# A change to a kernel

A Trainium2 kernel in Tile. Each change is traced through the code before it is run; then its result is given, and at the end why.

## The inputs

From the reference program:

~~~python
D_MODEL = 1024
BATCH = 1
SEQ = 256
DEPTH = 2
CTX_LEN = 256
GRID_W = 64
HEAD_DIM = 64
N_Q_HEADS = 4
N_KV_HEADS = 2
Q_PER_KV = N_Q_HEADS // N_KV_HEADS
Q_W = N_Q_HEADS * HEAD_DIM
KV_W = N_KV_HEADS * HEAD_DIM
FOURIER_GROUPS = 4
FOURIER_GROUP_W = 64
F_W = FOURIER_GROUPS * FOURIER_GROUP_W
N_BRANCH = 4
BRANCH_W = 256
IN_W = 3 * (Q_W + 2 * KV_W) + F_W + N_BRANCH * D_MODEL
Q_BLOCK = 128
WINDOW = 128
NA_KH_MAX = 8
NA_KW = 16
ROPE_THETA = 10000.0
N_EXPERTS = 16
EXPERT_FF = 1024
EC_CAPACITY = 2
N_MOD = 6
DN_ALPHA = (2 * DEPTH) ** 0.25
DN_BETA = (8 * DEPTH) ** -0.25
LN_EPS = 1e-6
RMS_EPS = 1e-6
NEG_INF = -1e30
kernel_name = "hybrid_gated_mixers_ec_moe_dit"
_drawn_inputs = setup_inputs
def setup_inputs(seed: int = 0) -> dict:
    key = jax.random.key(seed)
    ks = jax.random.split(key, 22)
    L, D, E, F = DEPTH, D_MODEL, N_EXPERTS, EXPERT_FF
    def nrm(k, shape, s):
        return jax.random.normal(k, shape, jnp.float32) * s
    return {
        "x": nrm(ks[0], (BATCH, SEQ, D), 1.0),
        "c": nrm(ks[1], (BATCH, D), 1.0),
        "ctx": nrm(ks[2], (BATCH, CTX_LEN, D), 1.0),
        "c_ctx": nrm(ks[3], (D,), 1.0),
        "w_mod": nrm(ks[4], (L, D, N_MOD * D), 0.5 * D ** -0.5),
        "b_mod": nrm(ks[5], (L, N_MOD * D), 0.02),
        "w_in": nrm(ks[6], (L, D, IN_W), D ** -0.5),
        "qk_gain": 1.0 + nrm(ks[7], (L, 2, HEAD_DIM), 0.1),
        "sink_logit": nrm(ks[8], (L, N_Q_HEADS), 0.5),
        "na_rpb": nrm(ks[9], (L, N_Q_HEADS, 2 * NA_KH_MAX - 1, 2 * NA_KW - 1), 0.5),
        "w_branch": nrm(ks[10], (L, N_BRANCH, BRANCH_W, D), DN_BETA * BRANCH_W ** -0.5),
        "w_out": nrm(ks[11], (L, D, D), DN_BETA * D ** -0.5),
        "ln1_g": 1.0 + nrm(ks[12], (L, D), 0.1),
        "ln1_b": nrm(ks[13], (L, D), 0.02),
        "w_router": nrm(ks[14], (L, D, E), D ** -0.5),
        "w_gate": nrm(ks[15], (L, E, D, F), D ** -0.5),
        "w_up": nrm(ks[16], (L, E, D, F), D ** -0.5),
        "w_down": nrm(ks[17], (L, E, F, D), DN_BETA * F ** -0.5),
        "ln2_g": 1.0 + nrm(ks[18], (L, D), 0.1),
        "ln2_b": nrm(ks[19], (L, D), 0.02),
    }
def setup_inputs(seed=0):
    import zlib
    import numpy as np
    out = dict(_drawn_inputs(seed))
    spreads = {}
    factors = {'ctx': 8.0,
     'c_ctx': 4.642,
     'b_mod': 8.0,
     'qk_gain': 8.0,
     'sink_logit': 171.72,
     'na_rpb': 8.0}
    for name, (base, spread) in spreads.items():
        noise = np.random.default_rng([zlib.crc32(name.encode()), seed]).standard_normal(out[name].shape)
        drawn = base * np.exp(spread * noise) if base else spread * noise
        out[name] = __import__('jax').numpy.asarray(drawn.astype(out[name].dtype))
    for name, factor in factors.items():
        out[name] = (out[name] * factor).astype(out[name].dtype)
    return out
~~~

## The kernel

This version passes the check below. Parts that the changes do not touch are left out, as marked.

~~~python
import math
from collections import deque
from contextlib import ExitStack, contextmanager
import concourse.bass as bass
import concourse.tile as tile
from concourse import mybir
from concourse._compat import with_exitstack
F32 = mybir.dt.float32
F32R = mybir.dt.float32r
AF = mybir.ActivationFunctionType
OP = mybir.AluOpType
AX = mybir.AxisListType.X
PSUM = bass.MemoryType.PSUM
D = 1024
S = 256
L = 2
NE = 16
CAP = 32
FF = 1024
NA = 2 * 8 - 1
NB = 2 * 16 - 1
ALPHA = (2 * L) ** 0.25
EPS = 1e-6
GATE0 = 1792
MIX = {"a": (0, 512), "f": (512, 256), "c": (768, 512), "d": (1280, 512)}
BR = {"a": 0, "f": 1, "c": 2, "d": 3}
CONST_COLS = {}
_o = 0
for _n, _w in (("cs", 1024), ("cc", 128), ("sc", 128), ("cos", 128), ("sin", 128),
               ("win", 256), ("nam", 64), ("tri", 128), ("flip", 128), ("iota", 32)):
    CONST_COLS[_n] = (_o, _o + _w)
    _o += _w
N_CONST = _o
def constants():
# ... lines 35 to 46 left out
    for g in range(2):
        s = slice(g * 64, g * 64 + 64)
        cc[s, s] = np.cos(a64) * norm
        sc[s, s] = -np.sin(a64) * norm
# ... lines 51 to 67 left out
    blocks["flip"] = (p[:, None] // 64 * 64 + 63 - p[:, None] % 64 == p[None, :]).astype(f4)
    blocks["iota"] = np.broadcast_to(np.arange(1, 33), (128, 32))
    out = np.empty((128, N_CONST), f4)
    for n, (a, b) in CONST_COLS.items():
        out[:, a:b] = blocks[n]
    sel = (p[:, None] % 32 == np.arange(16)[None, :]).astype(f4)
    return out, np.concatenate([np.eye(128, dtype=f4), sel], 1)
@with_exitstack
def trunk(ctx: ExitStack, tc: tile.TileContext, x, c, ctx_in, c_ctx, w_mod, b_mod, w_in, qk_gain,
          sink_logit, na_rpb, w_branch, w_out, ln1_g, ln1_b, w_router, w_gate, w_up, w_down,
          ln2_g, ln2_b, consts, ident_in, out):
    nc = tc.nc
    V, A, G, T = nc.vector, nc.scalar, nc.gpsimd, nc.tensor
    ctx.enter_context(tc.manual_schedule(engines={mybir.EngineType.SP, mybir.EngineType.Pool}))
    one = ctx.enter_context(tc.tile_pool(name="one", bufs=1))
    pool = ctx.enter_context(tc.tile_pool(name="pool", bufs=1))
    psum = ctx.enter_context(tc.tile_pool(name="psum", bufs=1, space=PSUM))
    N_RAW, N_W8, N_T2 = 4, 8, 7
    N4 = {"b4": 10, "p": 2, "pt": 2}
    def raw_t(shape):
        return pool.tile(shape, F32, name="raw", tag="raw", bufs=N_RAW)
    def w8(shape, dt=F32):
        return pool.tile(shape, dt, name="w8", tag="w8", bufs=N_W8)
    def b4(shape, tag="b4", dt=F32):
        return pool.tile(shape, dt, name=tag, tag=tag, bufs=N4[tag])
    def big(shape, tag, dt=F32):
        return pool.tile(shape, dt, name=tag, tag=tag, bufs=1)
    def t2(shape, dt=F32):
        return pool.tile(shape, dt, name="t2", tag="t2", bufs=N_T2)
    def st(shape, dt=F32):
        return pool.tile(shape, dt, name="st", tag="st", bufs=12)
    def ps_mm(shape=(128, 512)):
        return psum.tile(list(shape), F32, name="mm", tag="mm", bufs=4)
    def ps_t(shape=(128, 512)):
        return psum.tile(list(shape), F32, name="pt", tag="pt", bufs=2)
    def ps_s():
        return psum.tile([128, 2, 512], F32, name="ps", tag="ps", bufs=1)
    def bcast_row(ap, n):
        return bass.AP(tensor=ap.tensor, offset=ap.offset, ap=[[0, 128], [1, n]])
    idsel = one.tile([128, 144], F32, name="idsel")
    A.dma_start(idsel, ident_in)
    ident, sel = idsel[:, 0:128], idsel[:, 128:144]
    csrc = one.tile([16, 128], F32, name="csrc")
    nc.sync.dma_start(csrc[0:8], c.rearrange("o (k p) -> (o k) p", p=128))
    nc.sync.dma_start(csrc[8:16], c_ctx.rearrange("(k p) -> k p", p=128))
    cst = one.tile([128, N_CONST], F32, name="cst")
    def const(n):
        a, b = CONST_COLS[n]
        return cst[:, a:b]
    cs_t = const("cs").rearrange("p (t n) -> p t n", t=2)
    cos_t = const("cos").rearrange("p (t n) -> p t n", t=2)
    sin_t = const("sin").rearrange("p (t n) -> p t n", t=2)
    win_t = const("win").rearrange("p (t n) -> p t n", t=2)
    ones = one.tile([128, 128], F32, name="ones")
    V.memset(ones, 1.0)
    neg_half = one.tile([128, 8], F32, name="nhalf")
    V.memset(neg_half, -0.5)
    c_st = one.tile([128, 8, 38], F32, name="c_st")
    V.memset(c_st, 0.0)
    bT, modT, lnT = [], [], []
    for l in range(L):
        bT.append(one.tile([128, 48], F32, name=f"bT{l}"))
        modT.append(one.tile([128, 12, 4, 2], F32, name=f"modT{l}"))
        lnT.append(one.tile([128, 4, 8], F32, name=f"lnT{l}"))
    affp = one.tile([128, 2, 2, 32], F32, name="affp")
    V.memset(affp, 0.0)
    def load_bias(l):
        bsrc = t2([48, 128])
        G.dma_start(bsrc, b_mod[l].rearrange("(k p) -> k p", p=128))
        p = ps_t([128, 48])
        T.transpose(p, bsrc, ident[0:48, 0:48])
        V.tensor_copy(bT[l], p)
        lsrc = t2([32, 128])
        for n, v in enumerate((ln1_g, ln1_b, ln2_g, ln2_b)):
            G.dma_start(lsrc[8 * n:8 * n + 8], v[l].rearrange("(k p) -> k p", p=128))
        p = ps_t([128, 32])
        T.transpose(p, lsrc, ident[0:32, 0:32])
        V.tensor_copy(lnT[l].rearrange("p n k -> p (n k)"), p)
    def silu_c():
        e = t2([16, 128])
        A.activation(e, csrc, AF.Exp, scale=-1.0)
        V.tensor_scalar(e, e, 1.0, None, op0=OP.add)
        V.reciprocal(e, e)
        V.tensor_mul(e, e, csrc)
        p = ps_t([128, 2, 8])
        T.transpose(p.rearrange("p j k -> p (j k)"), e, ident[0:16, 0:16])
        V.tensor_copy(c_st[:, :, 6:8].rearrange("p k j -> p j k"), p)
    RAW = {}
    def mod_raw(l, ch):
        out_ = []
        for hf in range(2):
            def go(t, hf=hf):
                nc.sync.dma_start(t, w_mod[l, hf * 512:hf * 512 + 512, ch * 512:ch * 512 + 512]
                                  .rearrange("(k p) n -> p k n", p=128))
            out_.append((("mod", l, ch, hf), [128, 4, 512], go))
        return out_
    mrows = {}
    def mod_mm(l, ch):
        q = ch % 4
        p = ps_t()
        for r in range(2):
            for g in range(4):
# ... lines 170 to 172 left out
        if q == 0:
            mrows[l, ch // 4] = t2([128, 512])
            V.tensor_copy(mrows[l, ch // 4], p)
        else:
            m = mrows[l, ch // 4]
            V.tensor_tensor(m, m, p, op=OP.add)
    def mod_tr(l, grp):
        p = ps_t([128, 4, 8])
        for g in range(4):
            T.matmul(p[:, g], mrows[l, grp][:, g * 128:g * 128 + 128], sel[:, 0:8], start=True, stop=True)
        mt = modT[l][:, 4 * grp:4 * grp + 4]
        V.tensor_tensor(mt, p.rearrange("p g (q j) -> p q g j", j=2),
                        bT[l][:, grp * 16:grp * 16 + 16].rearrange("p (q g) -> p q g", g=4).unsqueeze(3)
                        .to_broadcast([128, 4, 4, 2]), op=OP.add)
        for ch in (2, 3, 8, 9):
            if ch // 4 == grp:
                V.tensor_scalar(modT[l][:, ch], modT[l][:, ch], 1.0, None, op0=OP.add)
    AB = {}
    def affine(l, half):
        ab = one.tile([128, 2, 8, 2], F32, name=f"ab{l}{half}")
        sh, sc_ = (modT[l][:, 2 * m:2 * m + 2].rearrange("p c g j -> p (c g) j") for m in (3 * half, 3 * half + 1))
        if l == 0 and half == 0:
            V.tensor_copy(ab[:, 0], sc_)
            V.tensor_copy(ab[:, 1], sh)
        else:
            g_, b_ = (lnT[l][:, 0], lnT[l][:, 1]) if half else (lnT[l - 1][:, 2], lnT[l - 1][:, 3])
            V.tensor_tensor(ab[:, 0], sc_, g_.unsqueeze(2).to_broadcast([128, 8, 2]), op=OP.mult)
            V.tensor_tensor(ab[:, 1], sc_, b_.unsqueeze(2).to_broadcast([128, 8, 2]), op=OP.mult)
            V.tensor_tensor(ab[:, 1], ab[:, 1], sh, op=OP.add)
        AB[l, half] = ab
    def mod_a(l, half, kt, j):
        return AB[l, half][:, 0, kt, j:j + 1]
    def mod_b(l, half, kt, j):
        return AB[l, half][:, 1, kt, j:j + 1]
    gbc = {}
    def g_bcast(l, m, j):
        t = b4([128, D])
        gbc[l, m, j] = t
        for n in range(2):
            p = ps_mm()
            for g in range(4):
                T.matmul(p[:, g * 128:g * 128 + 128],
                         modT[l][:, 2 * m + n, g, j:j + 1].to_broadcast([128, 128]), ident,
                         start=True, stop=True)
            A.activation(t[:, n * 512:n * 512 + 512], p, AF.Copy)
    def in_raw(l, m):
        c0, n = MIX[m]
        res = []
        if m == "f":
            def go(t):
                nc.sync.dma_start(t, w_in[l, :, c0:c0 + n].rearrange("(k p) n -> p k n", p=128))
            return [(("in", l, m, 0), [128, 8, 256], go)]
        for hf in range(2):
            def go(t, hf=hf):
                nc.sync.dma_start(t, w_in[l, hf * 512:hf * 512 + 512, c0:c0 + n]
                                  .rearrange("(k p) n -> p k n", p=128))
            res.append((("in", l, m, hf), [128, 4, 512], go))
        return res
    def gate_raw(l, i, dp):
        c0 = GATE0 + i * D + dp * 256
        def go(t):
            nc.sync.dma_start(t, w_in[l, :, c0:c0 + 256].rearrange("(k p) n -> p k n", p=128))
        return (("gate", l, i, dp), [128, 8, 256], go)
    def wb_raw(l, i):
        def go(t):
            nc.sync.dma_start(t, w_branch[l, i].rearrange("(k p) n -> p k n", p=128))
        return (("wb", l, i), [128, 2, D], go)
    def wo_raw(l, n, hf):
        def go(t):
            nc.sync.dma_start(t, w_out[l, hf * 512:hf * 512 + 512, n * 512:n * 512 + 512]
                              .rearrange("(k p) n -> p k n", p=128))
        return (("wo", l, n, hf), [128, 4, 512], go)
    def ex_raw(l, e, kind, q):
        w = {"g": w_gate, "u": w_up, "d": w_down}[kind]
        def go(t):
            nc.sync.dma_start(t, w[l, e, q * 256:q * 256 + 256, :].rearrange("(k p) n -> p k n", p=128))
        return (("ex", l, e, kind, q), [128, 2, D], go)
    def load_h():
        st_["h"] = []
        for t in range(4):
            h = b4([128, D], "pt" if t % 2 else "p")
            src = x[0] if t < 2 else ctx_in[0]
            nc.sync.dma_start(h, src[(t % 2) * 128:(t % 2) * 128 + 128, :])
            st_["h"].append(h)
    events = []
    def ev(fn, raws=(), lead=None):
        events.append((fn, list(raws)))
# ... lines 260 to 262 left out
    def inorder(*engines):
        with ExitStack() as es:
            for e in engines:
                if e in tail:
                    es.enter_context(tc.issue_after(tail[e]))
            start = len(nc.cur_bb.bb.instructions)
            yield
        for i in nc.cur_bb.bb.instructions[start:]:
            if i.engine in engines:
                tail[i.engine] = i
    def split(key, src, alloc):
        shape = list(src.shape)
        hi, lo = alloc(shape), alloc(shape)
        with inorder(mybir.EngineType.Activation):
            A.activation(hi, src, AF.Copy)
        V.tensor_tensor(lo, src, hi.bitcast(F32), op=OP.subtract)
        split_done[key] = (hi, lo)
    def ws(shape):
        return b4(shape, dt=F32R)
    def wbs(shape, dt=F32R):
        return pool.tile(shape, dt, name="wbs", tag="wbs", bufs=4)
    st_ = {}
    def main(fn, *args):
        with inorder(mybir.EngineType.PE):
            return fn(*args)
    def layer(l):
        last = l == L - 1
        NT = 2 if last else 4
        NTOK = NT * 128
        hs = st_.get("h")
        loc = {}
        def ut_alloc():
            loc["uh"] = [w8([128, 4, 512], F32R) for _ in range(2)]
            loc["ul"] = [w8([128, 4, 512], F32R) for _ in range(2)]
# ... lines 297 to 309 left out
        def uh(kt, a, b):
            return loc["uh"][kt // 4][:, kt % 4, a:b]
        def ul(kt, a, b):
            return loc["ul"][kt // 4][:, kt % 4, a:b]
        def small_loads():
            gq = pool.tile([128, 2, 64], F32, name="gq", tag="gq")
            G.dma_start(gq, bass.AP(tensor=qk_gain.tensor, offset=qk_gain.offset + l * 128, ap=[[0, 128], [1, 128]]))
            loc["gq"] = gq
            snk = pool.tile([128, 2, 4], F32, name="snk", tag="snk")
            G.dma_start(snk[:, 0], bass.AP(tensor=sink_logit.tensor, offset=sink_logit.offset + l * 4, ap=[[0, 128], [1, 4]]))
            V.tensor_scalar(snk[:, 1], snk[:, 0], 8.0, None, op0=OP.mult)
            loc["snk"] = snk
            wr = one.tile([128, 8, 32], F32, name="wr", tag="wr")
            G.memset(wr, 0.0)
            G.dma_start(wr[:, :, 0:NE], w_router[l].rearrange("(k p) e -> p k e", p=128))
            loc["wr"] = wr
# ... lines 326 to 363 left out
        def post_alloc(m):
            qk[m] = (big([128, 4, 512], "q8", F32R), big([128, 3, 512], "k8", F32R))
            vv[m] = pool.tile([128, 4, 128], F32, name="v", tag="v", bufs=1)
        def rope(src, t, nh):
            b = t2([128, 6, 64])[:, 0:nh]
            cb = cos_t[:, t].unsqueeze(1).to_broadcast([128, nh, 64])
            s4 = src.rearrange("p h (f b d) -> p h f b d", f=2, b=2)
            b4_ = b.rearrange("p h (f b d) -> p h f b d", f=2, b=2)
            sn = sin_t[:, t].rearrange("p (f b d) -> p f b d", f=2, b=2)
            for blk in range(2):
                V.tensor_tensor(b4_[:, :, :, blk], s4[:, :, :, 1 - blk],
                                sn[:, :, blk].unsqueeze(1).to_broadcast([128, nh, 2, 16]), op=OP.mult)
            V.tensor_tensor(src, src, cb, op=OP.mult)
            V.tensor_tensor(src, src, b, op=OP.add)
# ... lines 378 to 426 left out
        def br_alloc(m):
            br[BR[m]] = w8([128, 2, 2, NTOK], F32R)
        def br_out(m, src, kv, ts):
            hi, lo = br[BR[m]][:, 0, kv, ts], br[BR[m]][:, 1, kv, ts]
            A.activation(hi, src, AF.Copy)
            V.tensor_tensor(lo, src, hi.bitcast(F32), op=OP.subtract)
        def scores(m, u):
            qT, kT = qk[m]
            s = ps_s()
            def qk_mm(dst, h, t, k0, k1):
                kv = h // 2
                r = slice(64 * kv, 64 * kv + 64)
                ts = slice(t * 128, t * 128 + 128)
                T.matmul(dst, qT[:, h, ts], kT[:, kv, k0:k1], start=True, stop=False)
                T.matmul(dst, qT[r, h, ts], kT[r, 2, k0:k1], start=False, stop=True)
            nm, rs = st([128, 8]), st([128, 8])
            P = b4([128, 2, 512], "p")
# ... lines 444 to 488 left out
        def p_tr(m, u):
            P = loc["P", m, u]
# ... lines 491 to 500 left out
            else:
                pt = b4([128, 2, 2, 2, 128], "pt")
                for kt in range(2):
# ... lines 504 to 508 left out
                    dst = pt[:, kt]
                    (A.activation(dst, p, AF.Copy) if kt else V.tensor_copy(dst, p))
            loc["pt", m, u] = pt
        def pv(m, u):
            pt = loc["pt", m, u]
            if u[0] == "lat":
                _, t, kv = u
                o = ps_t([128, 128])
                for kt in range(4):
                    for hh in range(2):
                        T.matmul(o[hh * 64:hh * 64 + 64], vv[m][:, kt, kv * 64:kv * 64 + 64], pt[:, kt, hh],
                                 start=kt == 0, stop=kt == 3)
                br_out(m, o, kv, slice(t * 128, t * 128 + 128))
            else:
                _, t = u
                o = ps_t([128, 2, 128])
                for kv in range(2):
                    for kt in range(2):
                        for hh in range(2):
                            T.matmul(o[hh * 64:hh * 64 + 64, kv], vv[m][:, 2 + kt, kv * 64:kv * 64 + 64],
                                     pt[:, kt, kv, hh], start=kt == 0, stop=kt == 1)
                br_out(m, o, slice(0, 2), slice(t * 128, t * 128 + 128))
        def units():
            us = [("lat", t, kv) for t in range(2) for kv in range(2)]
            if not last:
                us += [("ctx", t) for t in (2, 3)]
            return us
        def fourier_a(s):
            g = loc["g"]
            AS = b4([128, 2, 512])
            for ct in range(2):
                p = ps_t()
                for t in range(2):
                    T.matmul(p, g[:, 2 * s + t, ct * 128:ct * 128 + 128], cs_t[:, t], start=t == 0, stop=t == 1)
                (A.activation(AS[:, ct], p, AF.Copy) if ct else V.tensor_copy(AS[:, ct], p))
            loc["as", s] = AS
        def fourier_b(s):
            AS = loc["as", s]
            o = ps_t([128, 2, 256])
            for ct in range(2):
                T.matmul(o[:, ct], const("cc"), AS[:, ct, 0:256], start=True, stop=False)
                T.matmul(o[:, ct], const("sc"), AS[:, ct, 256:512], start=False, stop=True)
            br_out("f", o, slice(0, 2), slice(s * 256, s * 256 + 256))
        mg = {}
        def gate_mm(i, dt):
            hi, lo = split_done["gate", l, i, dt]
            p = ps_mm([128, NTOK])
            n = 0
            for kt in range(8):
                for ww, uu in ((hi, uh), (lo, uh), (hi, ul)):
                    T.matmul(p, ww[:, kt], uu(kt, 0, NTOK), start=n == 0, stop=n == 23)
                    n += 1
            loc["gp"] = p
        def prod_mm(i, dt):
            hi, lo = split_done["wb", l, i, dt // 2]
            o = (dt % 2) * 128
            p = ps_mm([128, NTOK])
            n = 0
            for k in range(2):
                for ww, j in ((hi, 0), (lo, 0), (hi, 1)):
                    T.matmul(p, ww[:, k, o:o + 128], br[i][:, j, k], start=n == 0, stop=n == 5)
                    n += 1
            return p
        def gate_post(i, dt, gp, pp):
            e = t2([128, NTOK])
            A.activation(e, gp, AF.Tanh, scale=0.5)
            q = 1024 // NTOK
            if i == ORDER[0]:
                if dt % q == 0:
                    mg[dt // q] = b4([128, q, NTOK])
                V.scalar_tensor_tensor(mg[dt // q][:, dt % q], e, 1.0, pp, op0=OP.add, op1=OP.mult)
            else:
                V.scalar_tensor_tensor(e, e, 1.0, pp, op0=OP.add, op1=OP.mult)
                m = mg[dt // q][:, dt % q]
                G.tensor_tensor(m, m, e, op=OP.add)
        def merged_split(hf):
            hi, lo = w8([128, 4, NTOK], F32R), w8([128, 4, NTOK], F32R)
            loc["mh", hf], loc["ml", hf] = hi, lo
            q = 1024 // NTOK
            for k in range(4):
                dt = 4 * hf + k
                src = mg[dt // q][:, dt % q]
                A.activation(hi[:, k], src, AF.Copy, scale=0.5)
                V.scalar_tensor_tensor(lo[:, k], src, 0.5, hi[:, k].bitcast(F32), op0=OP.mult, op1=OP.subtract)
        def ln_rows(key, g_, b_, scale):
            t = (b4([128, D]), b4([128, D]))
            G.dma_start(t[0], bcast_row(g_, D))
            G.dma_start(t[1], bcast_row(b_, D))
            if scale != 1.0:
                for r in t:
                    G.tensor_scalar(r, r, scale, None, op0=OP.mult)
            loc[key] = t
        def residual(dst, z, key):
            g_, b_ = loc[key]
            G.tensor_tensor(dst, z, g_, op=OP.mult)
            G.tensor_tensor(dst, dst, b_, op=OP.add)
        def y_mm(n, t):
            p = ps_mm()
            k = 0
            for kt in range(8):
                hi, lo = split_done["wo", l, n, kt // 4]
                mh, ml = loc["mh", kt // 4][:, kt % 4], loc["ml", kt // 4][:, kt % 4]
                ts = slice(t * 128, t * 128 + 128)
                for aa, bb in ((mh, hi), (mh, lo), (ml, hi)):
                    T.matmul(p, aa[:, ts], bb[:, kt % 4], start=k == 0, stop=k == 23)
                    k += 1
            return p
        def y_post(n, t, p):
            h = st_["h"][t]
            s = slice(n * 512, n * 512 + 512)
            tmp = t2([128, 512])
            V.tensor_tensor(tmp, p, gbc[l, 2, t // 2][:, s], op=OP.mult)
            if l == 0:
                V.scalar_tensor_tensor(h[:, s], h[:, s], ALPHA, tmp, op0=OP.mult, op1=OP.add)
            else:
                V.tensor_tensor(h[:, s], h[:, s], tmp, op=OP.add)
            if n == 0:
                loc["bn", t] = st([128, 2, 6])
            V.bn_stats(loc["bn", t][:, n], h[:, s])
        def ln_stats(bn):
            ag = st([128, 4])
            V.bn_aggr(ag[:, 0:2], bn)
            V.tensor_scalar(ag[:, 2:3], ag[:, 1:2], EPS, None, op0=OP.add)
            G.tensor_tensor(ag[:, 3:4], ag[:, 2:3], neg_half[:, 0:1], op=OP.pow)
            return ag[:, 0:1], ag[:, 3:4]
        def normalise(h, bn):
            mu, rstd = ln_stats(bn)
            V.tensor_scalar(h, h, mu, rstd, op0=OP.subtract, op1=OP.mult)
        NS = NT // 2
        def route(t):
            z = st_["h"][t]
            s = t // 2
            u = b4([128, 8, 128])
            for hf in range(2):
                p = ps_t([128, 4, 128])
                for k in range(4):
                    kt = 4 * hf + k
                    T.transpose(p[:, k], z[:, kt * 128:kt * 128 + 128], ident)
                for k in range(4):
                    kt = 4 * hf + k
                    if k % 2:
                        A.activation(u[:, kt], p[:, k], AF.Identity, scale=mod_a(l, 1, kt, s), bias=mod_b(l, 1, kt, s))
                    else:
                        V.tensor_scalar(u[:, kt], p[:, k], mod_a(l, 1, kt, s), mod_b(l, 1, kt, s),
                                        op0=OP.mult, op1=OP.add)
            p = ps_mm([128, 128])
            for kt in range(8):
                g = kt % 4
                T.matmul(p[g * 32:g * 32 + 32], loc["wr"][:, kt], u[:, kt], start=kt < 4, stop=kt >= 4)
            part = t2([128, 128])
            A.activation(part, p, AF.Copy)
            lg = ps_t([128, NE])
            T.matmul(lg, part, sel, start=True, stop=True)
            sm, e = st([128, 4]), st([128, NE])
            V.tensor_reduce(sm[:, 0:1], lg, axis=AX, op=OP.max, negate=True)
            A.activation(e, lg, AF.Exp, bias=sm[:, 0:1], accum_out=sm[:, 1:2])
            V.reciprocal(sm[:, 2:3], sm[:, 1:2])
            V.tensor_scalar(affp[:, t % 2, s, 0:NE], e, sm[:, 2:3], None, op0=OP.mult)
        def choose():
            p = ps_t([64, 256])
            for t in range(2):
                T.transpose(p[:, t * 128:t * 128 + 128], affp[:, t].rearrange("p s e -> p (s e)"), ident)
            cur = t2([64, 256])
            V.tensor_copy(cur, p)
            m8 = st([64, 8])
            for r in range(CAP // 8):
                V.max(m8, cur)
                V.match_replace(cur, m8, cur, -1.0)
            V.tensor_scalar(cur, cur, -1.0, None, op0=OP.is_equal)
            p = ps_t([128, 2, 64])
            for t in range(2):
                T.transpose(p[:, t], cur[:, t * 128:t * 128 + 128], ident[0:64, 0:64])
            mk = t2([128, 2, 64])
            V.tensor_copy(mk, p)
            p = ps_t([128, 2, 64])
            T.matmul(p[:, 0], const("tri"), mk[:, 0], start=True, stop=True)
            T.matmul(p[:, 1], ones, mk[:, 0], start=True, stop=False)
            T.matmul(p[:, 1], const("tri"), mk[:, 1], start=False, stop=True)
            V.tensor_tensor(mk, p, mk, op=OP.mult)
            loc["mk"] = mk
        W = 32 * NS
        def onehot(gr):
            if gr == 0:
                o = big([128, 2, NE, W], "q8")
                loc["oh"] = [o[:, 0], o[:, 1]]
            es = slice(4 * gr, 4 * gr + 4)
            for t in range(2):
                for s in range(NS):
                    V.tensor_tensor(loc["oh"][t][:, es, s * 32:s * 32 + 32],
                                    loc["mk"][:, t, s * 32 + 4 * gr:s * 32 + 4 * gr + 4].unsqueeze(2)
                                    .to_broadcast([128, 4, 32]),
                                    const("iota").unsqueeze(1).to_broadcast([128, 4, 32]), op=OP.is_equal)
        def gather(gr, hf):
            if hf == 0:
                loc["xs", gr] = [b4([128, 4, 4, W]) for g in range(2)]
            xs = loc["xs", gr]
            e0 = 4 * gr + 2 * hf
            for k4 in range(2):
                p = ps_mm([128, 4, NS, 2, 32])
                for q in range(4):
                    kt = 4 * k4 + q
                    for s in range(NS):
                        for t in range(2):
                            T.matmul(p[:, q, s], st_["h"][2 * s + t][:, kt * 128:kt * 128 + 128],
                                     loc["oh"][t][:, e0:e0 + 2, s * 32:s * 32 + 32],
                                     start=t == 0, stop=t == 1)
                for q in range(4):
                    kt = 4 * k4 + q
                    for s in range(NS):
                        dst = xs[k4][:, q, 2 * hf:2 * hf + 2, s * 32:s * 32 + 32]
                        if (q + s) % 2:
                            A.activation(dst, p[:, q, s], AF.Identity, scale=mod_a(l, 1, kt, s),
                                         bias=mod_b(l, 1, kt, s))
                        else:
                            V.tensor_scalar(dst, p[:, q, s], mod_a(l, 1, kt, s), mod_b(l, 1, kt, s),
                                            op0=OP.mult, op1=OP.add)
        def scat_mat(gr):
            ow = t2([128, NS, 2, 4, 32])
            for s in range(NS):
                for t in range(2):
                    G.tensor_tensor(ow[:, s, t], loc["oh"][t][:, 4 * gr:4 * gr + 4, s * 32:s * 32 + 32],
                                    affp[:, t, s, 4 * gr:4 * gr + 4].unsqueeze(2).to_broadcast([128, 4, 32]),
                                    op=OP.mult)
            p = ps_t([128, NS, 2, 128])
            for s in range(NS):
                for t in range(2):
                    T.transpose(p[:, s, t], ow[:, s, t].rearrange("p e c -> p (e c)"), ident)
            sm = wbs([128, NS, 2, 128], F32)
            A.activation(sm, p, AF.Copy)
            loc["sm", gr] = sm
            y = big([128, NS, D], "k8")
            loc["y", gr] = [y[:, s] for s in range(NS)]
        moe = {}
        def swiglu(n, pg, pu):
            a = t2([n, 512])
            A.activation(a, pg, AF.Tanh, scale=0.5)
            V.scalar_tensor_tensor(a, a, 1.0, pg, op0=OP.add, op1=OP.mult)
            V.scalar_tensor_tensor(a, a, 0.5, pu, op0=OP.mult, op1=OP.mult)
            return a
        def gu0(e):
            xs = loc["xs", e // 4]
            pg, pu = ps_mm(), ps_mm()
            for kt in range(8):
                for kind, p in (("g", pg), ("u", pu)):
                    w = RAW["ex", l, e, kind, kt // 2]
                    for fh in range(2):
                        T.matmul(p[fh * 64:fh * 64 + 64], xs[kt // 4][:, kt % 4, e % 4],
                                 w[:, kt % 2, fh * 512:fh * 512 + 512], start=kt == 0, stop=kt == 7)
            return swiglu(128, pg, pu)
        def down0(e, a):
            p = ps_t([128, 4, 128])
            for q in range(4):
                T.transpose(p[:, q], a[:, q * 128:q * 128 + 128], ident)
            hT = t2([128, 4, 128])
            A.activation(hT, p, AF.Copy)
            pd = ps_mm()
            for f in range(8):
                w = RAW["ex", l, e, "d", f // 2]
# ... lines 767 to 777 left out
        def gu1(e):
            xs = loc["xs", e // 4]
            p = ps_mm()
            for kt in range(8):
                for j, kind in enumerate(("g", "u")):
                    w = RAW["ex", l, e, kind, kt // 2]
                    for fh in range(2):
                        r = j * 64 + fh * 32
                        T.matmul(p[r:r + 32], xs[kt // 4][:, kt % 4, e % 4],
                                 w[:, kt % 2, fh * 512:fh * 512 + 512], start=kt == 0, stop=kt == 7)
            return swiglu(64, p[0:64], p[64:128])
        def down1(e, a):
            p = ps_t([128, 4, 64])
            for q in range(4):
                T.transpose(p[:, q], a[:, q * 128:q * 128 + 128], ident[0:64, 0:64])
            hT = t2([128, 4, 64])
            A.activation(hT, p, AF.Copy)
            pd = ps_mm([128, 256])
            for f in range(8):
                w = RAW["ex", l, e, "d", f // 2]
# ... lines 798 to 802 left out
            for dq in range(4):
                V.tensor_tensor(loc["y", e // 4][0][r:r + 32, dq * 256:dq * 256 + 256], pd[dq * 32:dq * 32 + 32],
                                gbc[l, 5, 0][dq * 32:dq * 32 + 32, dq * 256:dq * 256 + 256], op=OP.mult)
        def scat(gr):
            for s in range(NS):
                for t in range(2):
                    p = ps_s()
                    for dh in range(2):
                        T.matmul(p[:, dh], loc["sm", gr][:, s, t], loc["y", gr][s][:, dh * 512:dh * 512 + 512],
                                 start=True, stop=True)
                    pv_ = p.rearrange("p a b -> p (a b)")
                    m = moe[2 * s + t]
                    V.tensor_tensor(m, m, pv_, op=OP.add)
        def moe_start(t):
            moe[t] = b4([128, D])
            residual(moe[t], st_["h"][t], "ln1")
        def moe_end(t):
            h = moe[t]
            bn = st([128, 2, 6])
            for n in range(2):
                V.bn_stats(bn[:, n], h[:, n * 512:n * 512 + 512])
# ... lines 824 to 828 left out
            for n in range(2):
                s = slice(n * 512, n * 512 + 512)
                V.scalar_tensor_tensor(h[:, s], h[:, s], mu, g_[:, s], op0=OP.subtract, op1=OP.mult)
                V.scalar_tensor_tensor(h[:, s], h[:, s], rstd, b_[:, s], op0=OP.mult, op1=OP.add)
                nc.sync.dma_start(out[0, t * 128:t * 128 + 128, s], h[:, s])
        ORDER = (1, 0, 2, 3)
        fill = deque()
        def f_(fn, raws=(), mark=None):
            fill.append((fn, list(raws), mark))
        marks = set()
        def run_fill(n):
            for _ in range(n):
                if fill:
                    fn, raws, mark = fill.popleft()
                    ev(fn, raws)
                    if mark:
                        marks.add(mark)
        def until(mark):
            while mark not in marks:
                run_fill(1)
# ... lines 849 to 852 left out
                def go(k=k):
                    if k == 0:
                        br_alloc(m)
                    if 1 <= k <= n:
                        p_tr(m, us[k - 1])
                    if k >= 2:
                        pv(m, us[k - 2])
                    if k < n:
                        scores(m, us[k])
                f_(go, mark=("br", BR[m]) if k == n + 1 else None)
        if l == 0:
            def start():
                silu_c()
                load_bias(0)
# ... lines 867 to 874 left out
        for kt in range(8):
# ... lines 876 to 878 left out
        else:
            def base():
                ln_rows("ln0", ln2_g[l - 1], ln2_b[l - 1], ALPHA)
                for t in range(2):
                    residual(st_["h"][t], st_["h"][t], "ln0")
            ev(base)
        ev(small_loads)
# ... lines 886 to 891 left out
        def filler(n):
            run_fill(n)
            if modq:
                ll, ch = modq.popleft()
                if (ll, ch) == (1, 0):
                    ev(lambda: load_bias(1))
                ev(lambda: mod_mm(ll, ch), mod_raw(ll, ch))
                if ch % 4 == 3:
                    ev(lambda: mod_tr(ll, ch // 4))
        def proj(m):
            rs = {r[0][3]: r for r in in_raw(l, m)}
            n = MIX[m][1]
            def sp(kp):
                key = ("in", l, m, 0 if m == "f" else kp // 2)
                k0 = 2 * kp if m == "f" else 2 * (kp % 2)
                need = [rs[key[3]]] if kp == 0 or (m != "f" and kp == 2) else []
                ev(lambda: split(("in", l, m, kp), RAW[key][:, k0:k0 + 2], ws), need)
            if m != "f":
# ... lines 910 to 917 left out
            if m == "f":
                ev(br_alloc_f)
                for s in range(NS):
                    ev(lambda s=s: fourier_a(s))
                    ev(lambda s=s: fourier_b(s))
                marks.add(("br", 1))
            else:
                for t in range(4):
# ... lines 926 to 928 left out
        def br_alloc_f():
            br_alloc("f")
# ... lines 931 to 933 left out
            def sp(dt):
                dp, d2 = divmod(dt, 2)
                r = gate_raw(l, i, dp)
                if dt == 0:
                    ev(lambda: None, [wb_raw(l, i)])
                ev(lambda: split(("gate", l, i, dt), RAW[r[0]][:, :, d2 * 128:d2 * 128 + 128], ws),
                   [] if d2 else [r])
                if d2 == 0:
                    ev(lambda: split(("wb", l, i, dp), RAW["wb", l, i][:, :, dp * 256:dp * 256 + 256], wbs))
            sp(0)
            for dt in range(8):
                def unit(dt=dt):
                    main(gate_mm, i, dt)
                    pp = main(prod_mm, i, dt)
                    prev, pend[0] = pend[0], (i, dt, loc["gp"], pp)
                    if prev:
                        gate_post(*prev)
                if dt < 7:
                    sp(dt + 1)
                ev(unit)
                filler(1)
            def flush():
                prev, pend[0] = pend[0], None
                gate_post(*prev)
            ev(flush)
        proj("a")
        proj("f")
        gate(1)
        proj("c")
        gate(0)
        f_(bias_table)
        proj("d")
        gate(2)
        gate(3)
        while fill:
            run_fill(1)
        if l == 0:
            ev(load_h)
        def prep():
            for j in range(NS):
                g_bcast(l, 2, j)
            affine(l, 1)
        ev(prep)
        ev(lambda: merged_split(0))
        def sp_wo(n, hf):
            r = wo_raw(l, n, hf)
            ev(lambda: split(r[0], RAW[r[0]], lambda sh: w8(sh, F32R)), [r])
        for hf in range(2):
            sp_wo(0, hf)
        ev(lambda: merged_split(1))
        yp = [None]
        def y_done(n, t, p):
            y_post(n, t, p)
            if n == 1:
                normalise(st_["h"][t], loc["bn", t])
                route(t)
        for n in range(2):
            for t in range(NT):
                def unit(n=n, t=t):
                    p = main(y_mm, n, t)
                    prev, yp[0] = yp[0], (n, t, p)
                    if prev:
                        y_done(*prev)
                ev(unit)
                if n == 0 and t == NT - 1:
                    for hf in range(2):
                        sp_wo(1, hf)
        def y_last():
            y_done(*yp[0])
            choose()
            onehot(0)
            gather(0, 0)
            scat_mat(0)
        ev(y_last)
        def moe_prep():
            for j in range(NS):
                g_bcast(l, 5, j)
            ln_rows("ln1", ln1_g[l], ln1_b[l], ALPHA)
            for t in range(NT):
                moe_start(t)
        gu, down = (gu1, down1) if last else (gu0, down0)
        for e in range(NE):
            gus = [ex_raw(l, e, k, q) for q in range(4) for k in ("g", "u")]
            ds = [ex_raw(l, e, "d", q) for q in range(4)]
            box = {}
            gr = e // 4
            def s1(e=e, box=box):
                box["a"] = gu(e)
            ev(s1, gus)
            if e == 0:
                ev(lambda: gather(0, 1))
                ev(moe_prep)
            if e % 4 == 0 and e:
                ev(lambda gr=gr: scat(gr - 1))
            if e % 4 == 1 and e < 12:
                ev(lambda gr=gr: onehot(gr + 1))
                ev(lambda gr=gr: scat_mat(gr + 1))
                ev(lambda gr=gr: gather(gr + 1, 0))
            if e % 4 == 2 and e < 12:
                ev(lambda gr=gr: gather(gr + 1, 1))
            def s2(e=e, box=box):
                down(e, box["a"])
            ev(s2, ds)
        if last:
            ev(lambda: ln_rows("ln2", ln2_g[l], ln2_b[l], 1.0))
        ev(lambda: scat(3))
        for t in range(NT):
            ev(lambda t=t: moe_end(t))
        def finish():
            st_["h"] = [moe[t] for t in range(NT)]
            if not last:
                affine(l + 1, 0)
        ev(finish)
    for l in range(L):
        layer(l)
    LEAD = 16
    flat = [(j, r) for j, (fn, rs) in enumerate(events) for r in rs]
    pos, used, n_ex = 0, 0, 0
    for j, (fn, rs) in enumerate(events):
        used += len(rs)
        while pos < min(len(flat), used + LEAD):
            key, shape, go = flat[pos][1]
            if key[0] == "ex" and ("wo", key[1], 1, 1) not in split_done:
                break
            if shape is None:
                go(None)
            else:
                if key[0] == "ex":
                    ring = n_ex % (N_RAW + N_W8)
                    n_ex += 1
                    RAW[key] = raw_t(shape) if ring < N_RAW else w8(shape)
                else:
                    n_ex = 0
                    RAW[key] = raw_t(shape)
                go(RAW[key])
            pos += 1
        fn()
_INS = ['x', 'c', 'ctx', 'c_ctx', 'w_mod', 'b_mod', 'w_in', 'qk_gain', 'sink_logit', 'na_rpb', 'w_branch',
        'w_out', 'ln1_g', 'ln1_b', 'w_router', 'w_gate', 'w_up', 'w_down', 'ln2_g', 'ln2_b']
_OUTS = [((1, 256, 1024), 'float32')]
def kernel(**inputs):
    import numpy as _np
    import concourse.bacc as _bacc
    import concourse.tile as _tile
    from concourse import mybir as _mybir
    from concourse.bass_utils import run_bass_kernel_spmd as _run
# ... lines 1080 to 1082 left out
    for name, a in [(n, _np.ascontiguousarray(inputs[n])) for n in _INS] + [("consts", tables), ("eye", eye)]:
        arrays[f"in_{name}_dram"] = a
        args.append(nc.dram_tensor(f"in_{name}_dram", a.shape, _mybir.dt.from_np(a.dtype), kind="ExternalInput").ap())
    for i, (shape, dtype) in enumerate(_OUTS):
        dt = _mybir.dt.from_np(_np.dtype(dtype))
        args.append(nc.dram_tensor(f"out_{i}_dram", shape, dt, kind="ExternalOutput").ap())
# ... lines 1089 to 1094 left out
~~~

## The check

Each version is built for the chip and then run in the instruction-level simulator with its race detector on. The run must end, and the outputs must be finite and agree with the reference within bounds. A version can fail by a data race, a semaphore race, a deadlock, NaN or inf, wrong values, a read of memory that it has not written, or a refusal by the build. The simulator fills memory that was never written with NaN and refuses most reads of bytes that still belong to an earlier tile. Tile gives a tile its slot at its first write; tiles of one tag take their slots in the order in which the code first writes them, while other ready work may be reordered; a deadlock over slots is found when the kernel is built.

## Change 1, to the kernel above

~~~diff
--- before.py
+++ after.py
@@ -107,7 +107,7 @@
     idsel = one.tile([128, 144], F32, name="idsel")
     A.dma_start(idsel, ident_in)
     ident, sel = idsel[:, 0:128], idsel[:, 128:144]
-    csrc = one.tile([16, 128], F32, name="csrc")
+    csrc = t2([16, 128])
     nc.sync.dma_start(csrc[0:8], c.rearrange("o (k p) -> (o k) p", p=128))
     nc.sync.dma_start(csrc[8:16], c_ctx.rearrange("(k p) -> k p", p=128))
     cst = one.tile([128, N_CONST], F32, name="cst")
@@ -664,69 +664,65 @@
             A.activation(e, lg, AF.Exp, bias=sm[:, 0:1], accum_out=sm[:, 1:2])
             V.reciprocal(sm[:, 2:3], sm[:, 1:2])
             V.tensor_scalar(affp[:, t % 2, s, 0:NE], e, sm[:, 2:3], None, op0=OP.mult)
-        def choose():
-            p = ps_t([64, 256])
+        def choose(s):
+            p = ps_t([32, 256])
             for t in range(2):
-                T.transpose(p[:, t * 128:t * 128 + 128], affp[:, t].rearrange("p s e -> p (s e)"), ident)
-            cur = t2([64, 256])
+                T.transpose(p[:, t * 128:t * 128 + 128], affp[:, t, s], ident)
+            cur = t2([32, 256])
             V.tensor_copy(cur, p)
-            m8 = st([64, 8])
+            m8 = st([32, 8])
             for r in range(CAP // 8):
                 V.max(m8, cur)
                 V.match_replace(cur, m8, cur, -1.0)
             V.tensor_scalar(cur, cur, -1.0, None, op0=OP.is_equal)
-            p = ps_t([128, 2, 64])
+            p = ps_t([128, 2, 32])
             for t in range(2):
-                T.transpose(p[:, t], cur[:, t * 128:t * 128 + 128], ident[0:64, 0:64])
-            mk = t2([128, 2, 64])
+                T.transpose(p[:, t], cur[:, t * 128:t * 128 + 128], ident[0:32, 0:32])
+            mk = pool.tile([128, 2, 32], F32, name="mk", tag="mk", bufs=2)
             V.tensor_copy(mk, p)
-            p = ps_t([128, 2, 64])
+            p = ps_t([128, 2, 32])
             T.matmul(p[:, 0], const("tri"), mk[:, 0], start=True, stop=True)
             T.matmul(p[:, 1], ones, mk[:, 0], start=True, stop=False)
             T.matmul(p[:, 1], const("tri"), mk[:, 1], start=False, stop=True)
             V.tensor_tensor(mk, p, mk, op=OP.mult)
-            loc["mk"] = mk
+            loc["mk", s] = mk
         W = 32 * NS
-        def onehot(gr):
-            if gr == 0:
-                o = big([128, 2, NE, W], "q8")
-                loc["oh"] = [o[:, 0], o[:, 1]]
-            es = slice(4 * gr, 4 * gr + 4)
+        def onehot(gr, s):
+            if s == 0:
+                loc["oh", gr] = t2([128, NS, 2, 4, 32])
             for t in range(2):
-                for s in range(NS):
-                    V.tensor_tensor(loc["oh"][t][:, es, s * 32:s * 32 + 32],
-                                    loc["mk"][:, t, s * 32 + 4 * gr:s * 32 + 4 * gr + 4].unsqueeze(2)
-                                    .to_broadcast([128, 4, 32]),
-                                    const("iota").unsqueeze(1).to_broadcast([128, 4, 32]), op=OP.is_equal)
-        def gather(gr, hf):
-            if hf == 0:
+                V.tensor_tensor(loc["oh", gr][:, s, t],
+                                loc["mk", s][:, t, 4 * gr:4 * gr + 4].unsqueeze(2).to_broadcast([128, 4, 32]),
+                                const("iota").unsqueeze(1).to_broadcast([128, 4, 32]), op=OP.is_equal)
+        def gather(gr, s):
+            if s == 0:
                 loc["xs", gr] = [b4([128, 4, 4, W]) for g in range(2)]
             xs = loc["xs", gr]
-            e0 = 4 * gr + 2 * hf
+            p = ps_s()
+            for t in range(2):
+                for n in range(2):
+                    T.matmul(p[:, n], loc["oh", gr][:, s, t].rearrange("p e c -> p (e c)"),
+                             st_["h"][2 * s + t][:, n * 512:n * 512 + 512], start=t == 0, stop=t == 1)
+            rows = b4([128, 2, 512])
+            V.tensor_copy(rows[:, 0], p[:, 0])
+            A.activation(rows[:, 1], p[:, 1], AF.Copy)
             for k4 in range(2):
-                p = ps_mm([128, 4, NS, 2, 32])
+                p = ps_t([128, 4, 4, 32])
+                for q in range(4):
+                    T.transpose(p[:, q].rearrange("p e c -> p (e c)"), rows[:, k4, q * 128:q * 128 + 128], ident)
                 for q in range(4):
                     kt = 4 * k4 + q
-                    for s in range(NS):
-                        for t in range(2):
-                            T.matmul(p[:, q, s], st_["h"][2 * s + t][:, kt * 128:kt * 128 + 128],
-                                     loc["oh"][t][:, e0:e0 + 2, s * 32:s * 32 + 32],
-                                     start=t == 0, stop=t == 1)
-                for q in range(4):
-                    kt = 4 * k4 + q
-                    for s in range(NS):
-                        dst = xs[k4][:, q, 2 * hf:2 * hf + 2, s * 32:s * 32 + 32]
-                        if (q + s) % 2:
-                            A.activation(dst, p[:, q, s], AF.Identity, scale=mod_a(l, 1, kt, s),
-                                         bias=mod_b(l, 1, kt, s))
-                        else:
-                            V.tensor_scalar(dst, p[:, q, s], mod_a(l, 1, kt, s), mod_b(l, 1, kt, s),
-                                            op0=OP.mult, op1=OP.add)
+                    dst = xs[k4][:, q, :, s * 32:s * 32 + 32]
+                    if q % 2:
+                        A.activation(dst, p[:, q], AF.Identity, scale=mod_a(l, 1, kt, s), bias=mod_b(l, 1, kt, s))
+                    else:
+                        V.tensor_scalar(dst, p[:, q], mod_a(l, 1, kt, s), mod_b(l, 1, kt, s),
+                                        op0=OP.mult, op1=OP.add)
         def scat_mat(gr):
             ow = t2([128, NS, 2, 4, 32])
             for s in range(NS):
                 for t in range(2):
-                    G.tensor_tensor(ow[:, s, t], loc["oh"][t][:, 4 * gr:4 * gr + 4, s * 32:s * 32 + 32],
+                    G.tensor_tensor(ow[:, s, t], loc["oh", gr][:, s, t],
                                     affp[:, t, s, 4 * gr:4 * gr + 4].unsqueeze(2).to_broadcast([128, 4, 32]),
                                     op=OP.mult)
             p = ps_t([128, NS, 2, 128])
@@ -986,7 +982,10 @@
             y_post(n, t, p)
             if n == 1:
                 normalise(st_["h"][t], loc["bn", t])
-                route(t)
+        def pick(s):
+            choose(s)
+            onehot(0, s)
+            gather(0, s)
         for n in range(2):
             for t in range(NT):
                 def unit(n=n, t=t):
@@ -994,15 +993,20 @@
                     prev, yp[0] = yp[0], (n, t, p)
                     if prev:
                         y_done(*prev)
+                    if n == 1 and t >= 2:
+                        route(t - 2)
+                        if t == 3:
+                            route(1)
+                            pick(0)
                 ev(unit)
                 if n == 0 and t == NT - 1:
                     for hf in range(2):
                         sp_wo(1, hf)
         def y_last():
             y_done(*yp[0])
-            choose()
-            onehot(0)
-            gather(0, 0)
+            for t in range(NT - 2, NT):
+                route(t)
+            pick(NS - 1)
             scat_mat(0)
         ev(y_last)
         def moe_prep():
@@ -1021,16 +1025,14 @@
                 box["a"] = gu(e)
             ev(s1, gus)
             if e == 0:
-                ev(lambda: gather(0, 1))
                 ev(moe_prep)
             if e % 4 == 0 and e:
                 ev(lambda gr=gr: scat(gr - 1))
-            if e % 4 == 1 and e < 12:
-                ev(lambda gr=gr: onehot(gr + 1))
-                ev(lambda gr=gr: scat_mat(gr + 1))
-                ev(lambda gr=gr: gather(gr + 1, 0))
-            if e % 4 == 2 and e < 12:
-                ev(lambda gr=gr: gather(gr + 1, 1))
+            if 0 < e % 4 <= NS and e < 12:
+                ev(lambda gr=gr, s=e % 4 - 1: onehot(gr + 1, s))
+                ev(lambda gr=gr, s=e % 4 - 1: gather(gr + 1, s))
+                if e % 4 == NS:
+                    ev(lambda gr=gr: scat_mat(gr + 1))
             def s2(e=e, box=box):
                 down(e, box["a"])
             ev(s2, ds)
~~~

### Trace

1. The diff, hunk by hunk.
   - `csrc` moves from pool `one` to tag `t2` (7 slots).
   - `choose(s)` works on one 32-row half, with tiles `[32, 256]` and `[128, 2, 32]`. `mk` moves to a new tag `mk` with 2 slots.
   - `onehot(gr, s)` writes a `t2` tile `[128, NS, 2, 4, 32]` in place of the `q8` tile.
   - `gather(gr, s)` multiplies into `ps_s`, copies to a new `b4` tile `rows`, transposes through `ps_t` and writes `xs`.
   - `scat_mat` reads the new one-hot layout.
   - `route` and `pick` move into the `n == 1` units and `y_last`.
   - The expert loop calls `onehot` and `gather` at `e % 4` from 1 to NS, and `scat_mat` at NS.

2. `csrc`. Does it lose its bytes before use? Two DMAs fill rows 0 to 7 and 8 to 15. The visible readers are `A.activation(e, csrc, ...)` and `V.tensor_mul(e, e, csrc)` in `silu_c`. The slot is released only after its readers, and 7 slots leave room for `e` and the bias tiles. Closed for the printed readers.

3. `choose(s)`. `affp[:, t, s]` is `[128, 32]`; its transpose is `[32, 128]`, filling `p[:, t*128:...]`. Columns 16 to 31 of `affp` hold the zeros of `V.memset(affp, 0.0)`, so nothing unwritten is read. The back transpose uses `ident[0:32, 0:32]` and gives `[128, 32]`. The prefix sums write `p[:, 0]` with one start, then `p[:, 1]` with start and accumulate. The second start clears bits of `p[:, 0]` in the shared bank, but that column group is already complete, and the Trainium skill's PSUM page says bits, not data, are cleared. Only columns 0 to 15 of `mk` are used. Two `mk` slots serve s = 0 and 1; layer 1's tile waits for `onehot(3, 0)` of layer 0, which precedes it. Sound.

4. Unit order in layer 0, NT = 4. At n = 1, t = 2, `y_done(1, 1)` runs, then `route(0)`; h[0] was normalised at t = 1. At t = 3, `y_done(1, 2)`, `route(1)` twice (as `route(t - 2)` and again under `t == 3`) and `pick(0)` follow. `y_last` finishes h[3], then routes 2 and 3 and calls `pick(1)`. In layer 1, NT = 2, no unit has t >= 2; `y_last` routes 0 and 1 and calls `pick(0)`. Every token block is routed before its choice.

5. `t2` with the one-hot held. After `oh(0)` in `pick(0)` come the `tmp` of `y_post(1, 3)`, two `part`, one `cur` and `ow`: six tiles with `oh`, within 7. Later, between `oh` at e = 1 and `scat_mat` at e = 2, the printed tiles are one `hT`, one `a` and `ow`. This closes on the printed allocations.

6. `gather` arithmetic. `oh[:, s, t]` flattened is `[128, 128]`, and h supplies `[128, 512]`. `p[:, 0]` and `p[:, 1]` of `ps_s` each fill one 2 KiB bank, so interleaving n inside t leaves the two accumulation groups in separate banks. `rows` is 4 KiB, the size of other `b4` tiles. Each transpose writes 128 columns, and four fill one `ps_t` bank. `dst` and `p[:, q]` are both `[128, 4, 32]`. The values come out right.

7. Does `rows` fit into tag `b4`, where `N4` gives 10 slots? For layer 0, h comes from `load_h` in tags `p` and `pt`, so it takes none. Up to `y_last`, the two `gbc[0, 2, j]`, the `u` tiles, two `xs(0)` and one `rows` fit. `moe_prep` then adds two `gbc[0, 5, j]`, two `ln1` rows and four `moe` tiles: with `xs(0)` that is 10. The `ln1` rows are released after the four `moe_start` calls, leaving 8 long-lived tiles: 2 + 4 + 2. Exact uses of `gbc[0, 5, j]` in `down0` are left out; the printed `down1` multiplies by `gbc[l, 5, 0]`, and `g_bcast` makes one per j for layer 0 likewise.

8. e = 1: `gather(1, 0)`. `rows` is written first and is the 9th tile. `xs(1)[0]` is the 10th. `xs(1)[1]` seems an 11th, but its first write reads the second `ps_t` tile, made by the last transposes that read `rows`. So `rows` can be released before that write. After the call the live tiles are 2 gbc, 4 moe, 2 `xs(0)` and 2 `xs(1)`: all 10.

9. e = 2: `gather(1, 1)` runs after `s1` of e = 2. Its first `b4` write is `V.tensor_copy(rows[:, 0], p[:, 0])`, which needs an 11th slot. Who can release one? `moe` is accumulated until `scat(3)` and `gbc[0, 5, j]` serves later experts. `xs(1)` is read from e = 4 on. `xs(0)` is read through `xs[kt // 4][:, kt % 4, e % 4]` until `gu0(3)`, so only `gu0(3)` can free a slot.

10. Could `gu0(3)` be moved ahead of the blocked copy? It takes `pg, pu = ps_mm(), ps_mm()`. In code order `down0(2)` stands before it and takes `pd = ps_mm()`, so `pg` gets its first write only after `pd`. Before `pd`, `down0(2)` takes a `ps_t` tile for transposing `a` into `hT`. That tile comes after the two `ps_t` tiles of `gather(1, 1)`, and those are written by transposes reading the blocked `rows`. The matmuls into `pd` are left out of `down0`, but `hT` is its prepared operand, as the transpose sequence shows.

11. The ring closes: `rows` of `gather(1, 1)` waits for `xs(0)`; `xs(0)` waits for `gu0(3)`; `gu0(3)` waits in tag `mm` behind `pd`; `pd` needs `hT`, whose `ps_t` tile stands behind the gather's transposes; these need `rows`. The old `gather` wrote straight from PSUM into `xs(1)` and needed only the ten.

12. Remaining places. In layer 1 h takes 2 `b4` tiles, `moe` 2, gbc 1, `xs` at most 4 and no second `gather` per group occurs, so `rows` is at most a 10th. `scat_mat` reads `loc["oh", gr][:, s, t]` after all `onehot` calls of that group. `ps_s` has one slot shared with `scat`, and each holder is drained by its own copies.

13. Weighing: layouts, order and arithmetic hold. The fault is slot pressure in `b4` at e = 2 of layer 0, independent of data. The forecast is a deadlock over slots, found while the kernel is built; the unseen `down0` lines are the remaining doubt.

Verdict before the run: it deadlocks (chance of passing: 7 in 100).

### Result

The version deadlocked.

~~~text
DeadlockException: Deadlock detected!
Tile b4_4654 (needed by I-4655, InstTensorCopy from kernel.py::707) is waiting for a slot of tag 'b4' (without tag= or offset=, a tile's tag is its name) of pool 'pool' (bufs=10); all of that tag's slots are held by b4_4159, b4_4160, b4_4392, b4_4405, b4_4424, b4_4427, b4_4430, b4_4433, b4_4529, b4_4530.
Tile w8_4601 (needed by I-4602, InstDMACopy from kernel.py::248) is waiting for a slot of tag 'w8' (without tag= or offset=, a tile's tag is its name) of pool 'pool' (bufs=8); all of that tag's slots are held by w8_4480, w8_4482, w8_4484, w8_4486, w8_4593, w8_4595, w8_4597, w8_4599.
If the tiles on a line above must be live at the same time, raise bufs= for their tag or give some of them another tag.
  line 1091, in kernel: with _tile.TileContext(nc) as tc:
~~~

## Trying a fix

Steps 9 to 11 found this ring. `b4_4654`, needed by I-4655 at line 707, is `rows` of `gather(1, 1)`, refused by the ten held slots with `bufs=10`. `w8_4601` is likely a weight prefetch behind the stalled `down0(2)`. `rows` needs storage outside `b4`; the vacated `q8` supplies it.

~~~diff
--- before.py
+++ after.py
@@ -704,5 +704,5 @@
                     T.matmul(p[:, n], loc["oh", gr][:, s, t].rearrange("p e c -> p (e c)"),
                              st_["h"][2 * s + t][:, n * 512:n * 512 + 512], start=t == 0, stop=t == 1)
-            rows = b4([128, 2, 512])
+            rows = big([128, 2, 512], "q8")
             V.tensor_copy(rows[:, 0], p[:, 0])
             A.activation(rows[:, 1], p[:, 1], AF.Copy)
~~~

`b4` returns to its ten long-lived tiles at e = 2, and `rows` takes 4 KiB in the existing 8 KiB slot of `q8`. That slot's projection tile is read out before `pick(0)`, and each `rows` is released by its own transposes, so one slot serves every call; layer 1 takes it after `gather(3, 1)`. No SBUF is added. What remains is a fault hidden by the deadlock, in a left-out part of `down0` or the unseen numerical comparison. Chance of passing: 88 in 100.

The patched version passed the check.

The patched version passed, which confirms that `rows` in `b4` caused the shortage; it was not run on a chip. It cures the fault: `q8` is free of projection tiles during the expert phase, and its 8 KiB slot holds the 4 KiB tile. With one slot, each `rows` now waits for the previous one's transposes, which do not depend on it. The reading of `w8_4601` as a prefetch behind `down0(2)` rests partly on left-out lines.

## Why change 1 failed

The rule comes from the check's description: a tile takes its slot at its first write, and tiles of one tag are first written in code order. A full tag therefore closes a ring when the work that frees a slot stands behind the waiting tile, whether through its data, through the order of an engine or through the first-write order of a tag; here it stood there through `pt` and `mm`. Before the change, `gather` wrote from PSUM into `xs` with no staging tile, so `b4` needed exactly its 10 slots.

On a chip. The build stops while the instructions are being ordered, so no program exists and nothing reaches a chip.

The trace in hindsight. Steps 9 to 11 decided it, and they hold. Step 10 leans on left-out lines of `down0` for `pd`, and step 7 for the uses of `gbc[0, 5, j]`; the holders listed in the message fit step 9's count. Step 10's ordering through `ps_t` and `mm` stays an argument from the code, since the message names only `b4` and `w8`. The result settles the doubt in step 13. No second fault was named, and the pass of the patched version shows none that the check finds.

To carry over. When a change adds a staging tile to a tag with fixed slots, count that tag's live tiles at each call of the function. Then check whether the work that frees a slot stands behind the new tile, through data, engine order or the first-write order of any tag.
